# A change to a kernel

A Trainium2 kernel in Tile for eight cores. Each change is traced through the code before it is run; then its result is given, and at the end why.

## The inputs

From the reference program:

~~~python
D_MODEL = 2048
BATCH = 1
SEQ = 256
DEPTH = 2
N_A_LAYERS = DEPTH // 2
N_B_LAYERS = DEPTH - N_A_LAYERS
EPS = 1e-6
GLA_HEADS = 4
GLA_KEY_DIM = D_MODEL // 2
GLA_VAL_DIM = D_MODEL
GLA_HEAD_K = GLA_KEY_DIM // GLA_HEADS
GLA_HEAD_V = GLA_VAL_DIM // GLA_HEADS
GLA_GATE_RANK = 16
GLA_GATE_NORMALIZER = 16.0
GLA_CHUNK = 64
MOBA_HEADS = 16
MOBA_HEAD_DIM = D_MODEL // MOBA_HEADS
MOBA_BLOCK = 256
MOBA_TOPK = 3
MOBA_Q_CHUNK = 32
REL_BUCKETS = 32
REL_MAX_DISTANCE = 128
FFN_HIDDEN = ((8 * D_MODEL // 3 + 255) // 256) * 256
CONV_WIDTH = 3
kernel_name = "yoco_gla_moba_convffn_t5bias"
_drawn_inputs = setup_float32
def setup_float32(seed: int = 0) -> dict:
    key = jax.random.key(0)
    ks = jax.random.split(key, 21)
    f32 = jnp.float32
    def nrm(k, shape, scale):
        return jax.random.normal(k, shape, f32) * scale
    def gain(k, shape):
        return 1.0 + 0.02 * jax.random.normal(k, shape, f32)
    D, KD, VD, R = D_MODEL, GLA_KEY_DIM, GLA_VAL_DIM, GLA_GATE_RANK
    HD = MOBA_HEADS * MOBA_HEAD_DIM
    F = FFN_HIDDEN
    return {
        "x": nrm(ks[0], (BATCH, SEQ, D), 1.0),
        "gla_norm": gain(ks[1], (N_A_LAYERS, D)),
        "gla_w_in": nrm(ks[2], (N_A_LAYERS, D, 2 * KD + 2 * VD), D ** -0.5),
        "gla_gk_w1": nrm(ks[3], (N_A_LAYERS, D, R), D ** -0.5),
        "gla_gk_w2": nrm(ks[4], (N_A_LAYERS, R, KD), R ** -0.5),
        "gla_gk_b": nrm(ks[5], (N_A_LAYERS, KD), 0.1),
        "gla_o_norm": gain(ks[6], (N_A_LAYERS, GLA_HEAD_V)),
        "gla_w_out": nrm(ks[7], (N_A_LAYERS, VD, D), VD ** -0.5),
        "kv_norm": gain(ks[8], (D,)),
        "kv_w": nrm(ks[9], (D, 2 * HD), D ** -0.5),
        "k_norm_w": gain(ks[10], (MOBA_HEAD_DIM,)),
        "moba_norm": gain(ks[11], (N_B_LAYERS, D)),
        "moba_w_q": nrm(ks[12], (N_B_LAYERS, D, HD), D ** -0.5),
        "moba_q_norm": gain(ks[13], (N_B_LAYERS, MOBA_HEAD_DIM)),
        "moba_w_out": nrm(ks[14], (N_B_LAYERS, HD, D), HD ** -0.5),
        "rel_bias": nrm(ks[15], (REL_BUCKETS, MOBA_HEADS), 0.2),
        "ffn_norm": gain(ks[16], (DEPTH, D)),
        "ffn_w_up": nrm(ks[17], (DEPTH, D, 2 * F), D ** -0.5),
        "ffn_conv_w": nrm(ks[18], (DEPTH, CONV_WIDTH, 2 * F), CONV_WIDTH ** -0.5),
        "ffn_conv_b": nrm(ks[19], (DEPTH, 2 * F), 0.02),
        "ffn_w_down": nrm(ks[20], (DEPTH, F, D), F ** -0.5),
    }
def setup_float32(seed=0):
    import zlib
    import numpy as np
    out = dict(_drawn_inputs(seed))
    spreads = {}
    factors = {'gla_o_norm': 4.389,
     'kv_norm': 8.0,
     'k_norm_w': 8.0,
     'moba_norm': 8.0,
     'moba_q_norm': 8.0,
     'ffn_norm': 3.051,
     'ffn_conv_b': 3.02,
     'rel_bias': 3.101}
    for name, (base, spread) in spreads.items():
        noise = np.random.default_rng([zlib.crc32(name.encode()), seed]).standard_normal(out[name].shape)
        drawn = base * np.exp(spread * noise) if base else spread * noise
        out[name] = __import__('jax').numpy.asarray(drawn.astype(out[name].dtype))
    for name, factor in factors.items():
        out[name] = (out[name] * factor).astype(out[name].dtype)
    return out
def setup_inputs():
    return {k: jnp.asarray(v).astype(jnp.bfloat16) for k, v in setup_float32(0).items()}
~~~

## The kernel

This version passes the check below.

~~~python
import math
import ml_dtypes
import numpy as np
import concourse.bass as bass
from concourse import mybir
ACT = mybir.ActivationFunctionType
ALU = mybir.AluOpType
AX = mybir.AxisListType
BF = mybir.dt.bfloat16
F32 = mybir.dt.float32
HF = mybir.dt.float16
G8 = [list(range(8))]
C8 = ("core_a", "core_b", "hbm")
EPS = 1e-6
H = 128
FH = 704
def input_shard_spec():
    return {
        "gla_gk_w2": (None, None, ("core_a", "core_b")),
        "gla_gk_b": (None, ("core_a", "core_b")),
        "gla_o_norm": (None, "hbm"),
        "gla_w_out": (None, None, C8),
        "kv_norm": (C8,),
        "moba_norm": (None, C8),
        "moba_w_q": (None, None, C8),
        "moba_w_out": (None, None, C8),
        "rel_bias": (None, C8),
        "ffn_norm": (None, C8),
    }
def _bucket_table():
    d = np.arange(255, -129, -1)
    n = np.maximum(d, 0)
    large = 16 + (np.log(np.maximum(n, 1).astype(np.float32) / np.float32(16))
                  / np.float32(math.log(8.0)) * np.float32(16)).astype(np.int32)
    large = np.minimum(large, 31)
    b = np.where(n < 16, n, large)
    t = np.zeros((33, 384), np.float32)
    for j in range(384):
        if d[j] < 0:
            t[32, j] = -1e30
        else:
            t[b[j], j] = 1.0
    return t.astype(ml_dtypes.bfloat16)
def kernel(tc, ins, outs):
    nc = tc.nc
    out = outs[0]
    mm = nc.tensor.matmul
    V, S, P = nc.vector, nc.scalar, nc.gpsimd
    oh_d = nc.inline_tensor(_bucket_table(), name="oh_tab")
    pm = np.zeros((8, 8), np.float32)
    for r in range(8):
        pm[r, (r // 2) * 2:(r // 2) * 2 + 2] = 1.0
    pm_d = nc.inline_tensor(pm, name="pair_tab")
    from contextlib import ExitStack
    with ExitStack() as st:
        cst = st.enter_context(tc.sbuf_pool(name="cst", bufs=1))
        wp = st.enter_context(tc.sbuf_pool(name="wp", bufs=1))
        wk = st.enter_context(tc.sbuf_pool(name="wk", bufs=2))
        rcv = st.enter_context(tc.sbuf_pool(name="rcv", bufs=1))
        ps = st.enter_context(tc.psum_pool(name="ps", bufs=1))
        drp = st.enter_context(tc.tile_pool(name="drp", bufs=1, space=bass.MemoryType.DRAM))
        st.enter_context(tc.manual_schedule())
        oall = [rcv.tile([128, 8, 2, H], HF, name=f"oall{i}") for i in range(2)]
        hall = [rcv.tile([128, 8, 2, H], HF, name=f"hall{i}") for i in range(2)]
        o5 = [rcv.tile([128, 8, 2, H], HF, name=f"o5{i}") for i in range(2)]
        hid1 = [rcv.tile([128, 8, 3, H], HF, name=f"hid1{i}") for i in range(2)]
        hid2 = [rcv.tile([128, 8, 3, H], HF, name=f"hid2{i}") for i in range(2)]
        fin = [o5[i][:].bitcast(BF).rearrange("p c m t -> p c (m t)") for i in range(2)]
        dnr = [hid1[i][:].rearrange("p c j t -> p (c j t)")[:, 0:2048].rearrange("p (c f) -> p c f", c=8) for i in range(2)]
        dns = [hid2[i][:].rearrange("p c j t -> p (c j t)")[:, 0:2048].rearrange("p (c f) -> p c f", c=8) for i in range(2)]
        ssr = [rcv.tile([128, 8, 1], F32, name=f"ssr{i}") for i in range(8)]
        idf = cst.tile([128, 128], F32, name="idf")
        P.memset(idf[:], 1.0)
        P.affine_select(out=idf[:], in_=idf[:], pattern=[[1, 128]], compare_op=ALU.is_equal, fill=0.0, base=0, channel_multiplier=-1)
        idb = cst.tile([128, 128], BF, name="idb")
        V.tensor_copy(idb[:], idf[:])
        idh = cst.tile([128, 128], HF, name="idh")
        V.tensor_copy(idh[:], idf[:])
        x = ins["x"]
        xb = wp.tile([128, 5, 2048], BF, name="xb", tag="wd")
        xt = [xb[:, i, :] for i in range(2)]
        xw = [xb[:, 2 + i, :].bitcast(HF).rearrange("p (j t) -> p j t", j=16) for i in range(2)]
        w1 = cst.tile([128, 16, 16], BF, name="w1")
        gnorm = cst.tile([128, 16], BF, name="gnorm")
        for i in range(2):
            nc.scalar.dma_start(out=xt[i], in_=x[0, i * H:(i + 1) * H, :])
            if i == 0:
                nc.scalar.dma_start(out=gnorm[:], in_=ins["gla_norm"][0, :].rearrange("(p j) -> p j", p=128))
                nc.scalar.dma_start(out=w1[:], in_=ins["gla_gk_w1"][0, :, :].rearrange("(p j) r -> p j r", p=128))
        pid = nc.sync.partition_id()
        head = nc.sync.snap(pid // 2)
        w2 = cst.tile([17, 256], BF, name="w2")
        nc.scalar.dma_start(out=w2[0:16, :], in_=ins["gla_gk_w2"][0, :, :])
        nc.scalar.dma_start(out=w2[16:17, :], in_=ins["gla_gk_b"][0:1, :])
        warm = cst.tile([1, 1], F32, name="warm")
        V.memset(warm[:], 0.0)
        S.activation(warm[:], warm[:], ACT.Exp)
        shared = [t[:] for t in (*oall, *hall, *o5, *hid1, *hid2, *ssr)]
        cc = st.enter_context(tc.collective(replica_groups=G8, shared_outs=shared, sems=32))
        sems = list(cc.sems)
        def bcast(dst, src, a2a=False):
            s = sems.pop(0)
            if a2a:
                n = cc.remote_dma_broadcast_einops(dst, src, remote_sem=s, rearrange="R p S f -> S p R f")
            else:
                n = cc.remote_dma_broadcast_einops(dst, src, remote_sem=s, repeat="R p f -> S p R f")
            cc.wait_inc(s, n, acquire=[dst])
        def w8(nm):
            return wp.tile([128, 16, 256], BF, name=nm, tag="w8", bufs=5)
        wi = ins["gla_w_in"]
        def load_in(nm, off):
            t = w8(nm)
            nc.sync.dma_start(out=t[:], in_=wi[0, :, bass.ds(off, 256)].rearrange("(p j) c -> p j c", p=128))
            return t
        wv = wp.tile([128, 16, 272], BF, name="wv", tag="up01")
        nc.sync.dma_start(out=wv[:, :, 0:256], in_=wi[0, :, bass.ds(pid * 256 + 2048, 256)].rearrange("(p j) c -> p j c", p=128))
        wq = load_in("wq", head * 256)
        wkk = load_in("wkk", head * 256 + 1024)
        wg = load_in("wg", pid * 256 + 4096)
        vec = cst.tile([12, 128], BF, name="vec")
        relb = cst.tile([33, 2], BF, name="relb")
        V.memset(relb[:], 1.0)
        oht = cst.tile([33, 384], BF, name="oht")
        pmask = cst.tile([128, 8], F32, name="pmask")
        nc.sync.dma_start(out=pmask[:], in_=pm_d[bass.ds(pid, 1), :].partition_broadcast(128))
        xs = cst.tile([128, 2, 256], BF, name="xs")
        nc.sync.dma_start(out=xs[:], in_=x[0, :, bass.ds(pid * 256, 256)].rearrange("(i p) c -> p i c", p=128))
        cvw = cst.tile([16, FH], BF, name="cvw")
        for au in range(2):
            cs = bass.ds(pid * FH + au * 8 * FH, FH)
            nc.sync.dma_start(out=cvw[au * 8:au * 8 + 6, :], in_=ins["ffn_conv_w"][:, :, cs].rearrange("l t c -> (l t) c"))
            nc.sync.dma_start(out=cvw[au * 8 + 6:au * 8 + 8, :], in_=ins["ffn_conv_b"][:, cs])
        def gate(d, g):
            if g is not None:
                tc.add_manual_dep(d.ins, g.ins.name, mybir.DependencyInfo(mybir.DependencyClass.Sync, mybir.DependencyReason.DATA), reason="pace")
        def load_w8(nm, src, g=None):
            t = w8(nm)
            d = nc.sync.dma_start(out=t[:], in_=src.rearrange("(k p) c -> p k c", p=128))
            gate(d, g)
            return t
        CW = (384, 320)
        def up_tiles(L):
            return {(au, ci): wp.tile([128, 16, 384 if (au, ci) != (1, 1) else 320], BF, name=f"up{L}{au}{ci}", tag=f"up{au}{ci}")
                    for ci in range(2) for au in range(2)}
        def up_piece(L, up, n, g=None):
            ci, au, kh = n // 4, (n // 2) % 2, n % 2
            w = CW[ci]
            src = ins["ffn_w_up"][L, kh * 1024:(kh + 1) * 1024, bass.ds(pid * FH + (au * 8 * FH + ci * 384), w)]
            d = nc.sync.dma_start(out=up[au, ci][:, kh * 8:(kh + 1) * 8, 0:w], in_=src.rearrange("(k p) c -> p k c", p=128))
            gate(d, g)
        def load_down(L, g=None):
            if L == 0:
                t = wp.tile([128, 5, 2048], BF, name="wd0", tag="wd")
                th = th0
                wsrc = ins["ffn_w_down"]
                for j in range(5):
                    d = nc.sync.dma_start(out=t[:, j, :], in_=wsrc[0, bass.ds(pid * FH + j * 128, 128), :])
                    gate(d, g)
                nc.sync.dma_start(out=th[64:128, :], in_=wsrc[0, bass.ds(pid * FH + 640, 64), :])
                return t, th
            t = wp.tile([128, 8, 5, 256], BF, name=f"wd{L}", tag="wd")
            th = wp.tile([128, 8, 256], BF, name=f"wdh{L}", tag="wdh")
            cs = bass.ds(pid * 256, 256)
            for c in range(8):
                d = nc.sync.dma_start(out=t[:, c, :, :], in_=ins["ffn_w_down"][L, c * FH:c * FH + 640, cs].rearrange("(j p) n -> p j n", p=128))
                gate(d, g)
            d = nc.sync.dma_start(out=th[64:128, :, :], in_=ins["ffn_w_down"][L, :, cs].rearrange("(c r) n -> r c n", r=FH)[640:704, :, :])
            return t, th
        onf = cst.tile([128, 128], F32, name="onf")
        V.memset(onf[:], 1.0)
        onb = cst.tile([128, 128], BF, name="onb")
        V.memset(onb[:], 1.0)
        nhalf = cst.tile([128, 1], F32, name="nhalf")
        V.memset(nhalf[:], -0.5)
        th0 = wp.tile([128, 2048], BF, name="wdh0", tag="wdh")
        V.memset(th0[0:64, :], 0.0)
        smask = cst.tile([128, 4, 64], F32, name="smask")
        V.memset(smask[:], 1.0)
        V.memset(smask[:, :, 0:1], 0.0)
        tsb = []
        for i in range(2):
            t = cst.tile([17, 128], HF, name=f"tsb{i}")
            V.memset(t[:], 1.0)
            tsb.append(t)
        def mmt(shape, dt=F32, nm="mm"):
            return ps.tile(shape, dt, name=nm, tag="mm", bufs=5)
        def smt(shape, dt=F32, nm="sm"):
            return ps.tile(shape, dt, name=nm, tag="sm", bufs=3)
        def bc2(ap, n):
            return ap.unsqueeze(1).to_broadcast([128, n, ap.shape[-1]])
        def bcast_col(col, nm):
            dg = wk.tile([128, 128], F32, name="dg", tag="dg")
            V.tensor_scalar(dg[:], idf[:], col, None, ALU.mult)
            p = smt([128, 128], nm="bcp")
            mm(p[:], onf[:], dg[:], start=True, stop=True)
            return p
        P.tensor_copy(wv[:, :, 256:272], w1[:])
        pw = smt([128, 128], nm="pwarm")
        for _ in range(24):
            mm(pw[:], idb[:], idb[:], start=True, stop=True)
        h = cst.tile([128, 2, 256], F32, name="h")
        rtok = []
        for i in range(2):
            ss = wk.tile([128, 1], F32, name="xss")
            S.activation(xb[:, 4, :], xt[i], ACT.Square, accum_out=ss[:])
            for b in range(2):
                pt = ps.tile([128, 8, 128], BF, name="ptr", tag="mm", bufs=5)
                xv = xt[i].rearrange("t (p j) -> t p j", j=16)
                for j in range(8):
                    nc.tensor.transpose(pt[:, j, :], xv[:, :, b * 8 + j], idb[:])
                V.tensor_tensor(xw[i][:, b * 8:(b + 1) * 8, :], pt[:], gnorm[:, b * 8:(b + 1) * 8].unsqueeze(2).to_broadcast([128, 8, 128]), ALU.mult)
            ms = wk.tile([128, 1], F32, name="xms")
            P.tensor_scalar(ms[:], ss[:], 1.0 / 2048, EPS, ALU.mult, ALU.add)
            rs = cst.tile([128, 1], F32, name=f"xrs{i}")
            P.tensor_tensor(rs[:], ms[:], nhalf[:], ALU.pow)
            rtok.append(rs)
        for r0, r1, ap in ((0, 2, ins["gla_o_norm"][0, :]), (6, 8, ins["ffn_norm"][0, :]), (2, 4, ins["kv_norm"][:]),
                           (4, 6, ins["moba_norm"][0, :]), (8, 10, ins["ffn_norm"][1, :]), (10, 11, ins["k_norm_w"][:]),
                           (11, 12, ins["moba_q_norm"][0, :])):
            P.dma_start(out=vec[r0:r1, :], in_=ap.rearrange("(m p) -> m p", p=128))
        P.dma_start(out=relb[0:32, :], in_=ins["rel_bias"][:, :])
        P.dma_start(out=oht[:], in_=oh_d[:, :])
        vt = []
        tkt = []
        for i in range(2):
            p = mmt([128, 272], nm="pv")
            for j in range(16):
                mm(p[:], xw[i][:, j, :], wv[:, j, :], start=(j == 0), stop=(j == 15))
            v = cst.tile([128, 256], HF, name=f"vt{i}", tag=f"gv{i}")
            S.activation(v[:], p[:, 0:256], ACT.Copy, scale=rtok[i][:])
            vt.append(v)
            t = wk.tile([128, 16], HF, name="tkt")
            V.tensor_scalar(t[:], p[:, 256:272], rtok[i][:], None, ALU.mult)
            tkt.append(t)
        for i in range(2):
            pt = smt([16, 128], HF, nm="tps")
            nc.tensor.transpose(pt[:], tkt[i][:], idh[:])
            V.tensor_copy(tsb[i][0:16, :], pt[:])
        def proj_T(w, i, nm, mid=None):
            p = mmt([128, 2, 128], nm=nm)
            for m in range(2):
                for j in range(16):
                    mm(p[:, m, :], w[:, j, m * 128:(m + 1) * 128], xw[i][:, j, :], start=(j == 0), stop=(j == 15))
                if mid is not None and m == 0:
                    mid()
            return p
        gke = []
        pgs = []
        def gk_start():
            for i in range(2):
                pg = smt([128, 2, 128], nm="gkp")
                for m in range(2):
                    mm(pg[:, m, :], w2[:, m * 128:(m + 1) * 128], tsb[i][:], start=True, stop=True)
                e = wk.tile([128, 256], F32, name="gke", tag="s0")
                pgf = pg[:].rearrange("p m t -> p (m t)")
                S.activation(e[:], pgf, ACT.Abs)
                S.activation(e[:], e[:], ACT.Exp, scale=-1.0)
                gke.append(e)
                pgs.append(pgf)
        pqs = [proj_T(wq, 0, "pq", gk_start)]
        rbc = []
        for i in range(2):
            bp = bcast_col(rtok[i][:], "rb")
            rb = cst.tile([128, 128], F32, name=f"rbc{i}", tag=f"gr{i}")
            V.tensor_copy(rb[:], bp[:])
            rbc.append(rb)
        pqs.append(proj_T(wq, 1, "pq"))
        for i in range(2):
            S.activation(gke[i][:], gke[i][:], ACT.Ln, bias=1.0)
        fq, fi, fe, dch = [], [], [], []
        for i in range(2):
            ls = wk.tile([128, 256], F32, name="gkls", tag="s1")
            V.scalar_tensor_tensor(ls[:], pgs[i], 0.0, gke[i][:], ALU.min, ALU.subtract)
            b = wk.tile([128, 4, 64], F32, name="gkb", tag="s2")
            V.tensor_tensor_scan(b[:].rearrange("p c t -> p (c t)"), smask[:].rearrange("p c t -> p (c t)"), ls[:], 0.0, ALU.mult, ALU.add)
            d = wk.tile([128, 4, 64], F32, name="gkd", tag="s3")
            V.tensor_tensor(d[:], b[:, :, 63:64].to_broadcast([128, 4, 64]), b[:], ALU.subtract)
            eb = wk.tile([128, 2, 128], F32, name=f"eb{i}", tag="s5")
            S.activation(eb[:].rearrange("p m (c t) -> p (m c) t", c=2), b[:], ACT.Exp, scale=1.0 / 16)
            en = wk.tile([128, 2, 128], F32, name=f"en{i}", tag="s6")
            S.activation(en[:].rearrange("p m (c t) -> p (m c) t", c=2), b[:], ACT.Exp, scale=-1.0 / 16)
            ee = wk.tile([128, 2, 128], F32, name=f"ee{i}", tag="s7")
            S.activation(ee[:].rearrange("p m (c t) -> p (m c) t", c=2), d[:], ACT.Exp, scale=1.0 / 16)
            dc = cst.tile([128, 2, 2], F32, name=f"dc{i}")
            V.tensor_copy(dc[:], eb[:].rearrange("p m (c t) -> p m c t", c=2)[:, :, :, 63])
            rb2 = bc2(rbc[i][:], 2)
            V.scalar_tensor_tensor(eb[:], eb[:], 1.0 / 16, rb2, ALU.mult, ALU.mult)
            P.tensor_tensor(en[:], en[:], rb2, ALU.mult)
            P.tensor_tensor(ee[:], ee[:], rb2, ALU.mult)
            fq.append(eb)
            fi.append(en)
            fe.append(ee)
            dch.append(dc)
        qd, KA, KB = [], [], []
        KE = cst.tile([128, 2, 128], F32, name="KE", tag="g0")
        QX = cst.tile([128, 2, 128], F32, name="QX", tag="g1")
        for i in range(2):
            pq = pqs[i]
            q = cst.tile([128, 2, 128], F32, name=f"qd{i}")
            V.tensor_tensor(q[:], pq[:], fq[i][:], ALU.mult)
            qd.append(q)
            if i == 1:
                P.tensor_copy(QX[:, :, 0:64], q[:, :, 0:64])
                P.tensor_tensor(QX[:, :, 64:128], q[:, :, 64:128], dch[1][:, :, 0:1].to_broadcast([128, 2, 64]), ALU.mult)
        for i in range(2):
            pk = proj_T(wkk, i, "pk")
            ka = cst.tile([128, 2, 128], F32, name=f"KA{i}", tag=f"ga{i}")
            kb = cst.tile([128, 2, 128], F32, name=f"KB{i}")
            V.memset(ka[:, :, 64:128], 0.0)
            V.tensor_tensor(ka[:, :, 0:64], pk[:, :, 0:64], fi[i][:, :, 0:64], ALU.mult)
            V.tensor_tensor(kb[:, :, 64:128], pk[:, :, 64:128], fi[i][:, :, 64:128], ALU.mult)
            V.tensor_tensor(kb[:, :, 0:64], pk[:, :, 0:64], fe[i][:, :, 0:64], ALU.mult)
            if i == 0:
                V.tensor_tensor(KE[:, :, 64:128], pk[:, :, 64:128], fe[i][:, :, 64:128], ALU.mult)
                P.tensor_tensor(KE[:, :, 0:64], kb[:, :, 0:64], dch[0][:, :, 1:2].to_broadcast([128, 2, 64]), ALU.mult)
            KA.append(ka)
            KB.append(kb)
        vecs = cst.tile([128, 12], F32, name="vecs")
        qnw = cst.tile([128, 1], F32, name="qnw")
        onw = cst.tile([128, 2], F32, name="onw")
        def small_vecs():
            pvv = smt([128, 12], BF, nm="pvec")
            nc.tensor.transpose(pvv[:], vec[:], idb[0:12, 0:12])
            V.tensor_copy(vecs[:], pvv[:])
            V.tensor_scalar(qnw[:], vecs[:, 11:12], 128.0 ** -0.5, None, ALU.mult)
            V.tensor_scalar(onw[:], vecs[:, 0:2], 0.5, None, ALU.mult)
            for i in range(2):
                pxs = smt([128, 2, 128], BF, nm="pxs")
                for m in range(2):
                    nc.tensor.transpose(pxs[:, m, :], xs[:, i, m * 128:(m + 1) * 128], idb[:])
                V.tensor_copy(h[:, :, i * H:(i + 1) * H], pxs[:])
        bias = cst.tile([128, 2, 256], BF, name="bias")
        skew = cst.tile([128, 2, 384], BF, name="skew", tag="ga0")
        def build_bias():
            rbl = cst.tile([33, 2, 128], BF, name="rbl")
            V.tensor_copy(rbl[:], relb[:].unsqueeze(2).to_broadcast([33, 2, 128]))
            for hd in range(2):
                pb = smt([128, 384], nm="pb")
                mm(pb[:], rbl[:, hd, :], oht[:], start=True, stop=True)
                V.tensor_copy(skew[:, hd, :], pb[:])
        def load_bias():
            scr = drp.tile([2, 128 * 384], BF, name="scr")
            nc.sync.dma_start(out=scr[:, :].rearrange("h (q j) -> q h j", j=384), in_=skew[:])
            nc.sync.dma_start(out=bias[:], in_=scr[:, 127:127 + 128 * 383].rearrange("h (q j) -> q h j", j=383)[:, :, 0:256])
        def gla_scores(i):
            p = mmt([128, 2, 128], nm="pS")
            for j in range(2):
                mm(p[:, 0, 0:64], KA[i][:, j, :], qd[i][:, j, 0:64], start=(j == 0), stop=(j == 1))
            for j in range(2):
                mm(p[:, 0, 64:128], KB[i][:, j, :], qd[i][:, j, 64:128], start=(j == 0), stop=(j == 1))
            a = cst.tile([128, 128], HF, name=f"att{i}")
            S.copy(a[:], p[:, 0, :])
            P.affine_select(out=a[:], in_=a[:], pattern=[[1, 128]], compare_op=ALU.is_ge, fill=0.0, base=0, channel_multiplier=-1)
            ax = None
            if i == 1:
                for j in range(2):
                    mm(p[:, 1, :], KE[:, j, :], QX[:, j, :], start=(j == 0), stop=(j == 1))
                ax = cst.tile([128, 128], HF, name="attx")
                S.copy(ax[:], p[:, 1, :])
            return a, ax
        def gla_out(i, a, ax):
            p = mmt([128, 2, 128], nm="pO")
            for m in range(2):
                if i == 1:
                    mm(p[:, m, :], vt[0][:, m * 128:(m + 1) * 128], ax[:], start=True, stop=False)
                mm(p[:, m, :], vt[i][:, m * 128:(m + 1) * 128], a[:], start=(i == 0), stop=True)
            sq = wk.tile([128, 2, 128], BF, name="osq", tag="s3")
            S.activation(sq[:], p[:], ACT.Square)
            return p, sq
        def col_sum(sq, nm):
            p = smt([128, 1], nm="cs")
            for m in range(2):
                mm(p[:], sq[:, m, :], onb[:, 0:1], start=(m == 0), stop=(m == 1))
            r = wk.tile([128, 1], F32, name="csr")
            d = V.tensor_copy(r[:], p[:])
            return r, d
        ssi = [0]
        def send_ss(rd):
            r, _ = rd
            t = ssr[ssi[0]]
            ssi[0] += 1
            bcast(t[:], r[:])
            return t
        def proj_g(pgt, i, m):
            for j in range(16):
                mm(pgt[:, m, :], wg[:, j, m * 128:(m + 1) * 128], xw[i][:, j, :], start=(j == 0), stop=(j == 15))
        def gla_gate(pgt, p, i):
            g = wk.tile([128, 2, 128], F32, name="gg", tag="s0")
            V.tensor_tensor(g[:], pgt[:], bc2(rbc[i][:], 2), ALU.mult)
            e = wk.tile([128, 2, 128], F32, name="ge", tag="s1")
            S.activation(e[:], g[:], ACT.Tanh, scale=0.5)
            V.scalar_tensor_tensor(e[:], e[:], 1.0, g[:], ALU.add, ALU.mult)
            o = wk.tile([128, 2, 128], F32, name="og", tag="s4")
            for m in range(2):
                V.scalar_tensor_tensor(o[:, m, :], e[:, m, :], onw[:, m:m + 1], p[:, m, :], ALU.mult, ALU.mult)
            return o
        def gla_rstd(sr):
            tmp = wk.tile([128, 8], F32, name="ptmp")
            V.tensor_tensor(tmp[:], sr[:].rearrange("p r o -> p (r o)"), pmask[:], ALU.mult)
            s1 = wk.tile([128, 1], F32, name="ps1")
            V.reduce_sum(s1[:], tmp[:], AX.X)
            V.tensor_scalar(s1[:], s1[:], 1.0 / 512, EPS, ALU.mult, ALU.add)
            P.tensor_tensor(s1[:], s1[:], nhalf[:], ALU.pow)
            return s1
        def gla_send(s1, o, i):
            bp = bcast_col(s1[:], "ob")
            pl = wk.tile([128, 2, 128], HF, name="opl", tag="s7")
            d = V.tensor_tensor(pl[:], o[:], bc2(bp[:], 2), ALU.mult)
            bcast(oall[i][:].rearrange("p c m t -> p c (m t)"), pl[:].rearrange("p m t -> p (m t)"))
            return d
        pgA = mmt([128, 2, 128], nm="pgt")
        proj_g(pgA, 0, 0)
        small_vecs()
        aA, _ = gla_scores(0)
        proj_g(pgA, 0, 1)
        pA, sqA = gla_out(0, aA, None)
        aB, axB = gla_scores(1)
        oA = gla_gate(pgA, pA, 0)
        rA = col_sum(sqA, "o")
        srA = send_ss(rA)
        pgB = mmt([128, 2, 128], nm="pgt")
        proj_g(pgB, 1, 0)
        pB, sqB = gla_out(1, aB, axB)
        s1A = gla_rstd(srA)
        proj_g(pgB, 1, 1)
        rB = col_sum(sqB, "o")
        srB = send_ss(rB)
        dA = gla_send(s1A, oA, 0)
        oB = gla_gate(pgB, pB, 1)
        s1B = gla_rstd(srB)
        dB = gla_send(s1B, oB, 1)
        wo = load_w8("wo", ins["gla_w_out"][0, :, :])
        up0 = up_tiles(0)
        for n in range(4):
            up_piece(0, up0, n)
        up_piece(0, up0, 4, rA[1])
        up_piece(0, up0, 5, dA)
        up_piece(0, up0, 6, dB)
        cw = cst.tile([128, 6, 16], F32, name="cw")
        pcw = smt([128, 6, 16], BF, nm="pcw")
        for j in range(5):
            nc.tensor.transpose(pcw[:, j, :], cvw[:, j * 128:(j + 1) * 128], idb[0:16, 0:16])
        pcw2 = smt([128, 2, 16], BF, nm="pcw2")
        nc.tensor.transpose(pcw2[:, 0, :], cvw[:, 576:704], idb[0:16, 0:16])
        nc.tensor.transpose(pcw2[0:64, 1, :], cvw[:, 640:704], idb[0:16, 0:16])
        V.tensor_copy(cw[:, 0:5, 0:8], pcw[:, 0:5, 0:8])
        V.tensor_scalar(cw[:, 0:5, 8:16], pcw[:, 0:5, 8:16], 0.5, None, ALU.mult)
        V.tensor_copy(cw[0:64, 5, 0:8], pcw2[0:64, 1, 0:8])
        V.tensor_scalar(cw[64:128, 5, 0:8], pcw2[64:128, 0, 8:16], 0.5, None, ALU.mult)
        def resid_send(p, i, sends):
            sl = slice(i * H, (i + 1) * H)
            V.tensor_tensor(h[:, :, sl], p, h[:, :, sl], ALU.add)
            first = None
            for n, (dst, vi) in enumerate(sends):
                pl = wk.tile([128, 2, 128], HF, name="hpl", tag="s6" if n == 0 else "s5")
                S.activation(pl[:, 0, :], h[:, 0, sl], ACT.Copy, scale=vecs[:, vi:vi + 1])
                d = V.tensor_scalar(pl[:, 1, :], h[:, 1, sl], vecs[:, vi + 1:vi + 2], None, ALU.mult)
                first = first or d
                bcast(dst[:].rearrange("p c m t -> p c (m t)"), pl[:].rearrange("p m t -> p (m t)"))
            sq = wk.tile([128, 2, 128], BF, name="hsq", tag="s7")
            S.activation(sq[:], h[:, :, sl], ACT.Square)
            return sq, d
        def out_proj(w, src, i, nm, mid=None):
            p = mmt([128, 2, 128], nm=nm)
            for m in range(2):
                for k in range(16):
                    mm(p[:, m, :], w[:, k, m * 128:(m + 1) * 128], src[i][:, k // 2, k % 2, :], start=(k == 0), stop=(k == 15))
                if mid is not None and m == 0:
                    mid()
            return p
        def tok_stat(ssx):
            s1 = wk.tile([128, 1], F32, name="ts1", bufs=4)
            V.reduce_sum(s1[:], ssx[:].rearrange("p r o -> p (r o)"), AX.X)
            V.tensor_scalar(s1[:], s1[:], 1.0 / 2048, EPS, ALU.mult, ALU.add)
            return s1
        def tok_rstd(ms):
            rs = wk.tile([128, 1], F32, name="trs", bufs=4)
            P.tensor_tensor(rs[:], ms[:], nhalf[:], ALU.pow)
            return rs
        build_bias()
        ssx = [None, None]
        pa = out_proj(wo, oall, 0, "pwo")
        sqa, gA = resid_send(pa[:], 0, [(hall[0], 6)])
        def ss_a():
            ssx[0] = send_ss(col_sum(sqa, "h"))
        pb_ = out_proj(wo, oall, 1, "pwo", ss_a)
        sqb, gB = resid_send(pb_[:], 1, [(hall[1], 6)])
        hbuf = cst.tile([128, 11, 2 + 256], HF, name="hbuf")
        V.memset(hbuf[:, :, 0:2], 0.0)
        class Up:
            def __init__(self, L, i, up, send):
                self.L, self.i, self.up, self.send = L, i, up, send
                self.rb = wk.tile([128, 128], F32, name="frb", tag="frb")
                self.pay = [wk.tile([128, 3, 128], HF, name=f"hp{k}", tag=f"s{4 + k}") for k in range(2)]
                self.lo = 2 + i * H
                self.pend = None
                self.last = None
                self.ps = {}
            def stats(self):
                rs = tok_rstd(tok_stat(ssx[self.i]))
                bp = bcast_col(rs[:], "fb")
                S.copy(self.rb[:], bp[:])
            def wcol(self, j, au, t):
                L = self.L
                if j == 5:
                    au = 0
                c = au * 8 + (L * 3 + t if t < 3 else 6 + L)
                return cw[:, j, c:c + 1]
            def mm(self, j, hook=None):
                i, up = self.i, self.up
                p = mmt([128, 2, 128], nm="pup")
                ci, o = j // 3, (j % 3) * 128
                na = 2 if j < 5 else 1
                for au in range(na):
                    w = 128
                    for k in range(16):
                        mm(p[:, au, :], up[au, ci][:, k, o:o + w], hall[i][:, k // 2, k % 2, :], start=(k == 0), stop=(k == 15))
                    if hook is not None and au == 0:
                        hook()
                self.ps[j] = p
            def ew(self, j):
                lo = self.lo
                na = 2 if j < 5 else 1
                p = self.ps[j]
                acc = wk.tile([128, 2, 128], F32, name="acc", tag=f"s{j % 2}")
                hb = hbuf[:, 2 * j:2 * j + na, :]
                V.tensor_tensor(hb[:, :, lo:lo + H], p[:, 0:na, :], bc2(self.rb[:], na), ALU.mult)
                for au in range(na):
                    S.activation(acc[:, au, :], hb[:, au, lo:lo + H], ACT.Identity, bias=self.wcol(j, au, 3), scale=self.wcol(j, au, 2))
                self.flush()
                for t in (1, 0):
                    for au in range(na):
                        V.scalar_tensor_tensor(acc[:, au, :], hb[:, au, lo - 2 + t:lo - 2 + t + H], self.wcol(j, au, t), acc[:, au, :], ALU.mult, ALU.add)
                si = wk.tile([128, 2, 128], F32, name="si", tag="s2")
                if j < 5:
                    S.activation(si[:, 0, :], acc[:, 0, :], ACT.Tanh, scale=0.5)
                else:
                    S.activation(si[64:128, 0, :], acc[0:64, 0, :], ACT.Tanh, scale=0.5)
                    S.activation(si[64:128, 1, :], acc[0:64, 0, :], ACT.Copy)
                self.pend = (j, acc, si)
            def flush(self):
                if self.pend is None:
                    return
                j, acc, si = self.pend
                self.pend = None
                dst = self.pay[j // 3][:, j % 3, :]
                if j < 5:
                    V.scalar_tensor_tensor(si[:, 1, :], si[:, 0, :], 1.0, acc[:, 0, :], ALU.add, ALU.mult)
                    self.last = P.tensor_tensor(dst, si[:, 1, :], acc[:, 1, :], ALU.mult)
                else:
                    V.memset(dst[0:64, :], 0.0)
                    V.scalar_tensor_tensor(si[64:128, 1, :], si[64:128, 0, :], 1.0, si[64:128, 1, :], ALU.add, ALU.mult)
                    self.last = V.tensor_tensor(dst[64:128, :], si[64:128, 1, :], acc[64:128, 0, :], ALU.mult)
                if self.send and j in (2, 5):
                    dstb = (hid1 if j == 2 else hid2)[self.i]
                    bcast(dstb[:].rearrange("p c j t -> p c (j t)"), self.pay[j // 3][:].rearrange("p j t -> p (j t)"))
        uA, uB = Up(0, 0, up0, False), Up(0, 1, up0, False)
        csb = []
        def ss_b():
            csb.append(col_sum(sqb, "h"))
            ssx[1] = send_ss(csb[-1])
            if len(csb) == 1:
                up_piece(0, up0, 7, csb[0][1])
                load_bias()
        def run_up(seq):
            prev = None
            for u, j, hook in seq:
                u.mm(j, hook)
                if prev is not None:
                    prev[0].ew(prev[1])
                prev = (u, j)
            prev[0].ew(prev[1])
        def uh_copy():
            V.tensor_copy(up0[0, 1][:, :, 320:384], up0[1, 1][:, :, 256:320])
        def stats_a():
            uA.stats()
            lw["wd"] = load_down(0)
            lw["kvk"] = load_w8("wkvk", ins["kv_w"][:, bass.ds(pid * 256, 256)])
            lw["kvv"] = load_w8("wkvv", ins["kv_w"][:, bass.ds(pid * 256 + 2048, 256)])
            lw["qq"] = load_w8("wqq", ins["moba_w_q"][0, :, :])
            lw["mo"] = load_w8("wmo", ins["moba_w_out"][0, :, :])
        lw = {}
        run_up([(uA, 0, ss_b), (uA, 1, stats_a), (uA, 2, uB.stats), (uB, 0, None), (uB, 1, None), (uB, 2, None),
                (uA, 3, uh_copy), (uB, 3, None), (uA, 4, None), (uA, 5, None), (uB, 4, None), (uB, 5, uA.flush)])
        (wd, wdh), wkvk, wkvv, wqq, wmo = (lw[k] for k in ("wd", "kvk", "kvv", "qq", "mo"))
        up1 = up_tiles(1)
        uA.flush()
        uB.flush()
        def down0(u, i, hook=None):
            d = None
            for c in range(8):
                p = mmt([128, 2, 128], nm="pdn")
                for m in range(2):
                    n0 = c * 256 + m * 128
                    for j in range(6):
                        l = wd[:, j, n0:n0 + 128] if j < 5 else wdh[:, n0:n0 + 128]
                        mm(p[:, m, :], l, u.pay[j // 3][:, j % 3, :], start=(j == 0), stop=(j == 5))
                pf = p[:].rearrange("p m t -> p (m t)")
                if c % 2:
                    d = V.tensor_copy(dns[i][:, c, :], pf)
                else:
                    S.copy(dns[i][:, c, :], pf)
                if c == 3 and hook is not None:
                    hook()
            bcast(dnr[i], dns[i], a2a=True)
            return d
        def sum8(i):
            p = mmt([128, 2, 128], nm="ps8")
            for r in range(8):
                mm(p[:].rearrange("p m t -> p (m t)"), idh[:], dnr[i][:, r, :], start=(r == 0), stop=(r == 7))
            return p
        for n in range(4):
            up_piece(1, up1, n)
        kA = down0(uA, 0)
        st2 = {}
        def hookD():
            p = sum8(0)
            st2[0] = resid_send(p[:], 0, [(hall[0], 2), (oall[0], 4)])
        kB = down0(uB, 1, hookD)
        ssx[0] = send_ss(col_sum(st2[0][0], "h"))
        kn = cst.tile([128, 2, 256], HF, name="kn", tag="g0")
        vm = [None, None]
        qn = [None, None]
        rsx = [None, None]
        etx = [None, None]
        def pr(p, o, w, src, i):
            for k in range(16):
                mm(p[:, o:o + 256], src[i][:, k // 2, k % 2, :], w[:, k, :], start=(k == 0), stop=(k == 15))
        def stat(i):
            ms = tok_stat(ssx[i])
            rsx[i] = tok_rstd(ms)
            etx[i] = wk.tile([128, 1], F32, name="et")
            V.tensor_scalar(etx[i][:], ms[:], EPS, None, ALU.mult)
        def pvm(i):
            pv = mmt([128, 256], nm="pmv")
            pr(pv, 0, wkvv, hall, i)
            v = cst.tile([128, 256], HF, name=f"vm{i}", tag=f"gv{i}")
            S.activation(v[:], pv[:], ACT.Copy, scale=rsx[i][:])
            vm[i] = v
        def squares(p, o):
            ss = wk.tile([128, 2], F32, name=f"qss{o}")
            sq = wk.tile([128, 128], BF, name="qsq", tag="s0")
            for a in range(2):
                S.activation(sq[:], p[:, o + a * 128:o + (a + 1) * 128], ACT.Square, accum_out=ss[:, a:a + 1])
            return ss
        def norm(i, p, o, ss):
            V.tensor_scalar(ss[:], ss[:], 1.0 / 128, etx[i][:], ALU.mult, ALU.add)
            P.tensor_tensor(ss[:], ss[:], nhalf[:].to_broadcast([128, 2]), ALU.pow)
            y = wk.tile([128, 2, 128], HF, name="qy", tag="s5" if o else "s6")
            V.tensor_tensor(y[:], p[:, o:o + 256].rearrange("p (a f) -> p a f", a=2), ss[:].unsqueeze(2).to_broadcast([128, 2, 128]), ALU.mult)
            return y
        def norm_T(i, y, isk):
            pt = smt([128, 2, 128], HF, nm="qkT")
            for a in range(2):
                nc.tensor.transpose(pt[:, a, :], y[:, a, :], idh[:])
            if isk:
                V.tensor_scalar(kn[:, :, i * H:(i + 1) * H], pt[:], vecs[:, 10:11], None, ALU.mult)
            else:
                qn[i] = cst.tile([128, 2, 128], HF, name=f"qn{i}", tag=f"gr{i}")
                V.tensor_scalar(qn[i][:], pt[:], qnw[:], None, ALU.mult)
        def scores(i):
            ns = 128 * (i + 1)
            p = mmt([128, 2, ns], nm="psc")
            nm = wk.tile([128, 2], F32, name="nmx")
            pe = wk.tile([128, 2, 256], BF, name="pe", tag="s2")
            sm = wk.tile([128, 2], F32, name="psum")
            for hd in range(2):
                mm(p[:, hd, :], qn[i][:, hd, :], kn[:, hd, 0:ns], start=True, stop=False)
                mm(p[:, hd, :], idb[:], bias[:, hd, 256 - ns:256], start=False, stop=True)
                V.tensor_reduce(nm[:, hd:hd + 1], p[:, hd, :], AX.X, ALU.max, negate=True)
                S.activation(pe[:, hd, 0:ns], p[:, hd, :], ACT.Exp, bias=nm[:, hd:hd + 1], accum_out=sm[:, hd:hd + 1])
            return pe, sm
        def soft_T(i, pesm):
            pe, sm = pesm
            ns = 128 * (i + 1)
            ptt = smt([128, 2, 2, 128], BF, nm="ptt")
            pts = wk.tile([128, 2, 2, 128], BF, name="pts", tag="s3")
            for hd in range(2):
                V.reciprocal(sm[:, hd:hd + 1], sm[:, hd:hd + 1])
                V.tensor_scalar(pe[:, hd, 0:ns], pe[:, hd, 0:ns], sm[:, hd:hd + 1], None, ALU.mult)
                for s in range(i + 1):
                    nc.tensor.transpose(ptt[:, hd, s, :], pe[:, hd, s * 128:(s + 1) * 128], idb[:])
                S.copy(pts[:, hd, 0:i + 1, :], ptt[:, hd, 0:i + 1, :])
            return pts
        def attn_out(i, pts):
            po = mmt([128, 2, 128], nm="pmo")
            for hd in range(2):
                for s in range(i + 1):
                    mm(po[:, hd, :], vm[s][:, hd * 128:(hd + 1) * 128], pts[:, hd, s, :], start=(s == 0), stop=(s == i))
            pl = wk.tile([128, 2, 128], HF, name="mopl", tag="s4")
            d = V.tensor_copy(pl[:], po[:])
            bcast(o5[i][:].rearrange("p c m t -> p c (m t)"), pl[:].rearrange("p m t -> p (m t)"))
            return d
        pqA = mmt([128, 512], nm="pqk")
        pr(pqA, 256, wkvk, hall, 0)
        ksA = squares(pqA, 256)
        p = sum8(1)
        st2[1] = resid_send(p[:], 1, [(hall[1], 2), (oall[1], 4)])
        stat(0)
        kyA = norm(0, pqA, 256, ksA)
        pr(pqA, 0, wqq, oall, 0)
        qsA = squares(pqA, 0)
        cs1 = col_sum(st2[1][0], "h")
        ssx[1] = send_ss(cs1)
        up_piece(1, up1, 4, cs1[1])
        up_piece(1, up1, 5, cs1[1])
        qyA = norm(0, pqA, 0, qsA)
        pvm(0)
        norm_T(0, kyA, True)
        pqB = mmt([128, 512], nm="pqk")
        pr(pqB, 256, wkvk, hall, 1)
        ksB = squares(pqB, 256)
        norm_T(0, qyA, False)
        stat(1)
        kyB = norm(1, pqB, 256, ksB)
        pr(pqB, 0, wqq, oall, 1)
        qsB = squares(pqB, 0)
        peA = scores(0)
        norm_T(1, kyB, True)
        qyB = norm(1, pqB, 0, qsB)
        pvm(1)
        tA = soft_T(0, peA)
        norm_T(1, qyB, False)
        mA = attn_out(0, tA)
        up_piece(1, up1, 6, mA)
        peB = scores(1)
        tB = soft_T(1, peB)
        mB = attn_out(1, tB)
        up_piece(1, up1, 7, mB)
        pa = out_proj(wmo, o5, 0, "pmw")
        sqa, gA = resid_send(pa[:], 0, [(hall[0], 8)])
        pb_ = out_proj(wmo, o5, 1, "pmw", ss_a)
        sqb, gB = resid_send(pb_[:], 1, [(hall[1], 8)])
        wd1, wdh1 = load_down(1, gB)
        uA, uB = Up(1, 0, up1, True), Up(1, 1, up1, True)
        h3t = oall[0][:].bitcast(F32).rearrange("p c m t -> p (c m t)")[:, 0:512].rearrange("p (i f) -> p i f", i=2)
        def h3_tok():
            for i in range(2):
                pt = smt([128, 256], nm="h3p")
                for m in range(2):
                    nc.tensor.transpose(pt[:, m * 128:(m + 1) * 128], h[:, m, i * H:(i + 1) * H], idf[:])
                S.copy(h3t[:, i, :], pt[:])
        def uh_copy1():
            V.tensor_copy(up1[0, 1][:, :, 320:384], up1[1, 1][:, :, 256:320])
        run_up([(uA, 0, ss_b), (uA, 1, uA.stats), (uA, 2, None), (uA, 3, uB.stats), (uA, 4, uh_copy1), (uA, 5, h3_tok)]
               + [(uB, j, uA.flush if j == 1 else None) for j in range(6)])
        uB.flush()
        for i in range(2):
            fo = o5[i][:].bitcast(BF).rearrange("p c m t -> p (c m t)")
            for q in range(2):
                w = 128
                p = mmt([128, w], nm="pfd")
                n = 0
                for j in range(6):
                    for c in range(8):
                        ht = (hid1 if j < 3 else hid2)[i][:, c, j % 3, :]
                        if j < 5:
                            l, r = ht, wd1[:, c, j, q * w:(q + 1) * w]
                        else:
                            l, r = ht[64:128, :], wdh1[64:128, c, q * w:(q + 1) * w]
                        mm(p[:], l, r, start=(n == 0), stop=(n == 47))
                        n += 1
                ob = wk.tile([128, w], BF, name="ob", tag="s4")
                V.tensor_tensor(ob[:], p[:], h3t[:, i, q * w:(q + 1) * w], ALU.add)
                dst = fo[:, q * 1024:(q + 1) * 1024].rearrange("p (c f) -> p c f", c=8)
                bcast(dst, ob[:])
                nc.sync.dma_start(out=out[0, i * H:(i + 1) * H, :].rearrange("t (c a f) -> t c a f", c=8, a=2)[:, :, q, :], in_=dst)
~~~

## The check

Each version is built for the chip and then run in the instruction-level simulator with its race detector on. The run must end, and the outputs must be finite and agree with the reference within bounds. A version can fail by a data race, a semaphore race, a deadlock, NaN or inf, wrong values, a read of memory that it has not written, or a refusal by the build. The simulator fills memory that was never written with NaN and refuses most reads of bytes that still belong to an earlier tile. Tile gives a tile its slot at its first write; tiles of one tag take their slots in the order in which the code first writes them, while other ready work may be reordered; a deadlock over slots is found when the kernel is built.

## Change 1, to the kernel above

~~~diff
--- before.py
+++ after.py
@@ -82,8 +82,9 @@
         xw = [xb[:, 2 + i, :].bitcast(HF).rearrange("p (j t) -> p j t", j=16) for i in range(2)]
         w1 = cst.tile([128, 16, 16], BF, name="w1")
         gnorm = cst.tile([128, 16], BF, name="gnorm")
-        for i in range(2):
-            nc.scalar.dma_start(out=xt[i], in_=x[0, i * H:(i + 1) * H, :])
+        nc.sync.dma_start(out=xt[0], in_=x[0, 0:H, :])
+        nc.scalar.dma_start(out=xt[1], in_=x[0, H:2 * H, :])
+        for i in range(2):
             if i == 0:
                 nc.scalar.dma_start(out=gnorm[:], in_=ins["gla_norm"][0, :].rearrange("(p j) -> p j", p=128))
                 nc.scalar.dma_start(out=w1[:], in_=ins["gla_gk_w1"][0, :, :].rearrange("(p j) r -> p j r", p=128))
@@ -342,7 +343,7 @@
             scr = drp.tile([2, 128 * 384], BF, name="scr")
             nc.sync.dma_start(out=scr[:, :].rearrange("h (q j) -> q h j", j=384), in_=skew[:])
             nc.sync.dma_start(out=bias[:], in_=scr[:, 127:127 + 128 * 383].rearrange("h (q j) -> q h j", j=383)[:, :, 0:256])
-        def gla_scores(i):
+        def gla_scores(i, mid=None):
             p = mmt([128, 2, 128], nm="pS")
             for j in range(2):
                 mm(p[:, 0, 0:64], KA[i][:, j, :], qd[i][:, j, 0:64], start=(j == 0), stop=(j == 1))
@@ -352,6 +353,8 @@
             S.copy(a[:], p[:, 0, :])
             P.affine_select(out=a[:], in_=a[:], pattern=[[1, 128]], compare_op=ALU.is_ge, fill=0.0, base=0, channel_multiplier=-1)
             ax = None
+            if mid is not None:
+                mid()
             if i == 1:
                 for j in range(2):
                     mm(p[:, 1, :], KE[:, j, :], QX[:, j, :], start=(j == 0), stop=(j == 1))
@@ -414,18 +417,21 @@
         aA, _ = gla_scores(0)
         proj_g(pgA, 0, 1)
         pA, sqA = gla_out(0, aA, None)
-        aB, axB = gla_scores(1)
         oA = gla_gate(pgA, pA, 0)
-        rA = col_sum(sqA, "o")
-        srA = send_ss(rA)
+        cA = []
+        def mid_a():
+            cA.append(col_sum(sqA, "o"))
+            cA.append(send_ss(cA[0]))
+        aB, axB = gla_scores(1, mid_a)
+        rA, srA = cA
         pgB = mmt([128, 2, 128], nm="pgt")
         proj_g(pgB, 1, 0)
         pB, sqB = gla_out(1, aB, axB)
         s1A = gla_rstd(srA)
+        dA = gla_send(s1A, oA, 0)
         proj_g(pgB, 1, 1)
         rB = col_sum(sqB, "o")
         srB = send_ss(rB)
-        dA = gla_send(s1A, oA, 0)
         oB = gla_gate(pgB, pB, 1)
         s1B = gla_rstd(srB)
         dB = gla_send(s1B, oB, 1)
@@ -530,7 +536,8 @@
                 self.flush()
                 for t in (1, 0):
                     for au in range(na):
-                        V.scalar_tensor_tensor(acc[:, au, :], hb[:, au, lo - 2 + t:lo - 2 + t + H], self.wcol(j, au, t), acc[:, au, :], ALU.mult, ALU.add)
+                        E = P if (au == 1 and t == 0) else V
+                        E.scalar_tensor_tensor(acc[:, au, :], hb[:, au, lo - 2 + t:lo - 2 + t + H], self.wcol(j, au, t), acc[:, au, :], ALU.mult, ALU.add)
                 si = wk.tile([128, 2, 128], F32, name="si", tag="s2")
                 if j < 5:
                     S.activation(si[:, 0, :], acc[:, 0, :], ACT.Tanh, scale=0.5)
@@ -581,7 +588,7 @@
             lw["mo"] = load_w8("wmo", ins["moba_w_out"][0, :, :])
         lw = {}
         run_up([(uA, 0, ss_b), (uA, 1, stats_a), (uA, 2, uB.stats), (uB, 0, None), (uB, 1, None), (uB, 2, None),
-                (uA, 3, uh_copy), (uB, 3, None), (uA, 4, None), (uA, 5, None), (uB, 4, None), (uB, 5, uA.flush)])
+                (uA, 3, uh_copy), (uA, 4, None), (uA, 5, None), (uB, 3, None), (uB, 4, uA.flush), (uB, 5, None)])
         (wd, wdh), wkvk, wkvv, wqq, wmo = (lw[k] for k in ("wd", "kvk", "kvv", "qq", "mo"))
         up1 = up_tiles(1)
         uA.flush()
@@ -600,7 +607,7 @@
                     d = V.tensor_copy(dns[i][:, c, :], pf)
                 else:
                     S.copy(dns[i][:, c, :], pf)
-                if c == 3 and hook is not None:
+                if c == 4 and hook is not None:
                     hook()
             bcast(dnr[i], dns[i], a2a=True)
             return d
@@ -625,7 +632,7 @@
         etx = [None, None]
         def pr(p, o, w, src, i):
             for k in range(16):
-                mm(p[:, o:o + 256], src[i][:, k // 2, k % 2, :], w[:, k, :], start=(k == 0), stop=(k == 15))
+                mm(p[:], src[i][:, k // 2, k % 2, :], w[:, k, :], start=(k == 0), stop=(k == 15))
         def stat(i):
             ms = tok_stat(ssx[i])
             rsx[i] = tok_rstd(ms)
@@ -641,13 +648,13 @@
             ss = wk.tile([128, 2], F32, name=f"qss{o}")
             sq = wk.tile([128, 128], BF, name="qsq", tag="s0")
             for a in range(2):
-                S.activation(sq[:], p[:, o + a * 128:o + (a + 1) * 128], ACT.Square, accum_out=ss[:, a:a + 1])
+                S.activation(sq[:], p[:, a * 128:(a + 1) * 128], ACT.Square, accum_out=ss[:, a:a + 1])
             return ss
         def norm(i, p, o, ss):
             V.tensor_scalar(ss[:], ss[:], 1.0 / 128, etx[i][:], ALU.mult, ALU.add)
             P.tensor_tensor(ss[:], ss[:], nhalf[:].to_broadcast([128, 2]), ALU.pow)
             y = wk.tile([128, 2, 128], HF, name="qy", tag="s5" if o else "s6")
-            V.tensor_tensor(y[:], p[:, o:o + 256].rearrange("p (a f) -> p a f", a=2), ss[:].unsqueeze(2).to_broadcast([128, 2, 128]), ALU.mult)
+            V.tensor_tensor(y[:], p[:].rearrange("p (a f) -> p a f", a=2), ss[:].unsqueeze(2).to_broadcast([128, 2, 128]), ALU.mult)
             return y
         def norm_T(i, y, isk):
             pt = smt([128, 2, 128], HF, nm="qkT")
@@ -691,13 +698,14 @@
             d = V.tensor_copy(pl[:], po[:])
             bcast(o5[i][:].rearrange("p c m t -> p c (m t)"), pl[:].rearrange("p m t -> p (m t)"))
             return d
-        pqA = mmt([128, 512], nm="pqk")
-        pr(pqA, 256, wkvk, hall, 0)
-        ksA = squares(pqA, 256)
+        pkA = mmt([128, 256], nm="pk")
+        pr(pkA, 256, wkvk, hall, 0)
+        ksA = squares(pkA, 256)
         p = sum8(1)
         st2[1] = resid_send(p[:], 1, [(hall[1], 2), (oall[1], 4)])
         stat(0)
-        kyA = norm(0, pqA, 256, ksA)
+        kyA = norm(0, pkA, 256, ksA)
+        pqA = mmt([128, 256], nm="pq")
         pr(pqA, 0, wqq, oall, 0)
         qsA = squares(pqA, 0)
         cs1 = col_sum(st2[1][0], "h")
@@ -707,12 +715,13 @@
         qyA = norm(0, pqA, 0, qsA)
         pvm(0)
         norm_T(0, kyA, True)
-        pqB = mmt([128, 512], nm="pqk")
-        pr(pqB, 256, wkvk, hall, 1)
-        ksB = squares(pqB, 256)
+        pkB = mmt([128, 256], nm="pk")
+        pr(pkB, 256, wkvk, hall, 1)
+        ksB = squares(pkB, 256)
         norm_T(0, qyA, False)
         stat(1)
-        kyB = norm(1, pqB, 256, ksB)
+        kyB = norm(1, pkB, 256, ksB)
+        pqB = mmt([128, 256], nm="pq")
         pr(pqB, 0, wqq, oall, 1)
         qsB = squares(pqB, 0)
         peA = scores(0)
~~~

### Trace

1. The diff, hunk by hunk.
 - `xt[0]` is loaded on `nc.sync`, `xt[1]` on `nc.scalar`, both before `gnorm` and `w1`; tile `xb` (tag `wd`).
 - `gla_scores` gains `mid`, called after `P.affine_select`.
 - GLA order: `gla_gate(pgA, pA, 0)` precedes `gla_scores(1, mid_a)`; `col_sum` and `send_ss` run inside `mid_a`; `gla_send(s1A, oA, 0)` precedes `proj_g(pgB, 1, 1)`, so its semaphore is popped earlier.
 - In `Up.ew`, the `au == 1, t == 0` tap goes to GpSimd.
 - The layer 0 `run_up` list becomes A3 A4 A5 B3 B4 B5, with `uA.flush` in B4.
 - `down0` calls its hook at `c == 4`.
 - `pr`, `squares` and `norm` drop the column offset; `pqk` [128,512] becomes `pk` and `pq` [128,256], tag `mm`.

2. x load. Does every byte of `xt` still have a writer? `x[0, 0:H, :]` fills `xb[:, 0, :]` and `x[0, H:2 * H, :]` fills `xb[:, 1, :]`, as the loop did. The regions are disjoint, so two issuing queues do not meet. The readers `S.activation(xb[:, 4, :], xt[i], ...)` and the transposes depend on the tile's writes, and Tile places a completion wait per producer. The remaining loop still loads `gnorm` and `w1` once, at `i == 0`. Closed.

3. `mid` in `gla_scores(1)`. The tile `p` is live across `mid_a`. `mid_a` takes `smt([128,1])`, tag `sm`, and no `mm` slot, so nothing waits on `p`. Its operand `sqA` was written in `gla_out(0)`, earlier in the code. `rA, srA = cA` unpacks two entries: the pair from `col_sum` and the `ssr` tile. `rA[1]` is the copy instruction, which `up_piece(0, up0, 4, rA[1])` expects.
 The later `KE` matmuls write `p[:, 1, :]` in the bank that `S.copy(a[:], p[:, 0, :])` reads. Could that collide? Both are accesses to one tile by two engines, and the bank-level tracking orders them. Their `start` clears written bits only, and the first half is already final.

4. `gla_gate` moved up. It reads `pgA` (both halves done by `proj_g(pgA, 0, 1)`), `pA`, `rbc[0]` and `onw` (written in `small_vecs`). All precede it. The `mm` tiles are still taken as pgt, pS, pO, pS, pgt, pO, and `pgA` and `pA` now fall free sooner. Tags `s0`, `s1`, `s4` get the same sequence of tiles. `sqA` and `sqB` take the two slots of `s3` after the last read of the `gkd` tiles.

5. `gla_send(s1A, oA, 0)` moved up. Can the exchange deadlock? Semaphore order was srA, srB, dA and is now srA, dA, srB, identically on all cores since the same program builds each. `s1A` needs `srA`, whose send is issued in `mid_a`; no core makes that send depend on `srB` or `dA`. Each broadcast keeps its own semaphore through `sems.pop(0)`, and the total number is unchanged, so 32 still suffices. `opl` takes a tag `s7` slot; the `ee` tiles were last read in the `KB`/`KE` products. In `sm`, `bcp` comes before the second `cs`, and each is drained by an instruction that does not need the next. TensorE may stall on the statistic before `proj_g(pgB, 1, 1)`, but that product is no input of the statistic.

6. The GpSimd tap. Operands: `hb` (fp16, SBUF), `self.wcol(j, 1, 0)` (fp32 [128,1], SBUF), `acc[:, 1, :]` (fp32, SBUF). No operand is in PSUM, which the Trainium skill's PSUM page forbids to GpSimd. For `j == 5`, `na` is 1, so the half-partition case never gets there. Ordering: ScalarE writes `acc[:, 1]`, VectorE applies t=1, GpSimd t=0, and then `flush` reads it with `P.tensor_tensor`. The engine changes carry tracked dependencies, and each GpSimd core stays on its own partitions. Is `scalar_tensor_tensor` accepted on this engine? The Trainium skill does not say; its GPSIMD page states that elementwise work there is slower, not that this form is barred. This stays as a residual risk of a refusal.

7. The new `run_up` order, by hand, with two slots each for `si` (`s2`) and the `acc` tags.
 - ew A2 leaves A2 pending. ew B0 takes the other `si` slot; B1 and B2 reuse it as B0 and B1 are flushed. After ew B2, A2 and B2 hold both `si` slots and both `s0` slots.
 - ew A3: `acc` from `s1` (A1, B1 already flushed), flushes A2, `si` takes A2's slot.
 - ew A4: `acc` in `s0` takes A2's slot beside B2; flushes A3; `si` takes A3's slot.
 - ew A5: `s1` free; flushes A4; `si` takes A4's slot. B2 is still pending, which leaves one working slot, enough each time.
 - mm B4 runs its hook after `au == 0`: A5 has had its `ew` (run after mm B3), so `uA.flush` finishes it.
 - ew B3: flushes B2. B4 and B5 follow singly. The closing `uA.flush()` finds nothing and `uB.flush()` does B5.
 A strict rotation would make `si` B1 wait for A2, held until ew A3; but that prefix is identical in the passing kernel, which builds, so slots come from whatever is free. No cycle.

8. Data order in that list. `uB` reads `hbuf` columns 128 and 129 for the same j, written by `uA` of that j: A3, A4, A5 all precede B3. `uh_copy` runs inside A3, after `up0[1,1]` is loaded by pieces 6 and 7; its columns 320:384 are used only at j=5. Piece 7 is issued in `ss_b`, inside A0. The `pay` tiles occupy two slots each of `s4` and `s5`, one per `Up`, and `down0(uA, 0)` reads them after their writes.

9. `c == 4`. At the hook, chunks 0 to 4 of `dns[1]` are evacuated and `sum8(0)` waits for `dnr[0]`, sent at the end of `down0(uA, 0)`. The loop goes to 7, so the hook runs exactly once.

10. Projections. `pr` now writes `p[:]`: [128,256], matching the 256 weight columns, 1 KiB in one bank. `pvm` passes a [128,256] tile with o=0, so it is unchanged. `squares` reads 0:128 and 128:256. `norm` reshapes 256 to (2,128), and `o` still picks `s5` for k and `s6` for q. `pkA` feeds `ksA`/`kyA`, `pqA` feeds `qsA`/`qyA`, and likewise for B; no name is read before its definition. In `mm`: pkA, ps8, pqA, pmv, pkB, pqB, psc. At `scores(0)` only `pqB` and `psc` need be live, with `pkB` released by `kyB`, under five. Separate tiles also keep a `start` from touching a neighbouring group.

11. Weighing. The reorderings close on backward dependencies and free slots, and the narrower tiles have consistent shapes. The riskiest new access is the GpSimd tap into `acc[:, 1, :]`; its ordering closes on `self.last = P.tensor_tensor(dst, si[:, 1, :], acc[:, 1, :], ALU.mult)` and the tracked tile, while its acceptance by the build is not shown. The forecast is a pass, with a build refusal as the main alternative.

Verdict before the run: it passes the check (chance of passing: 73 in 100).

### Result

The version was refused by the build.

~~~text
ValueError: I-957: Engine Pool is invalid for TensorScalarPtr instruction. Must be DVE. A scalar_tensor_tensor runs only on the Vector engine (DVE), and the compiler refuses the program. Use nc.vector.scalar_tensor_tensor
~~~

## Trying a fix

Step 6 left this refusal open: the message's Pool engine and TensorScalarPtr are E.scalar_tensor_tensor with E = P, at au == 1, t == 0. GpSimd needs a form the kernel already builds there: tensor_tensor multiply by the broadcast weight, then add; si[:, 1, :], free until the flush, holds the product.

~~~diff
--- before.py
+++ after.py
@@ -535,9 +535,12 @@
                     S.activation(acc[:, au, :], hb[:, au, lo:lo + H], ACT.Identity, bias=self.wcol(j, au, 3), scale=self.wcol(j, au, 2))
                 self.flush()
+                si = wk.tile([128, 2, 128], F32, name="si", tag="s2")
                 for t in (1, 0):
                     for au in range(na):
-                        E = P if (au == 1 and t == 0) else V
-                        E.scalar_tensor_tensor(acc[:, au, :], hb[:, au, lo - 2 + t:lo - 2 + t + H], self.wcol(j, au, t), acc[:, au, :], ALU.mult, ALU.add)
-                si = wk.tile([128, 2, 128], F32, name="si", tag="s2")
+                        if au == 1 and t == 0:
+                            P.tensor_tensor(si[:, 1, :], hb[:, 1, lo - 2:lo - 2 + H], self.wcol(j, 1, 0).to_broadcast([128, H]), ALU.mult)
+                            P.tensor_tensor(acc[:, 1, :], si[:, 1, :], acc[:, 1, :], ALU.add)
+                        else:
+                            V.scalar_tensor_tensor(acc[:, au, :], hb[:, au, lo - 2 + t:lo - 2 + t + H], self.wcol(j, au, t), acc[:, au, :], ALU.mult, ALU.add)
                 if j < 5:
                     S.activation(si[:, 0, :], acc[:, 0, :], ACT.Tanh, scale=0.5)
~~~

Every scalar_tensor_tensor is on VectorE again, while the tap stays on GpSimd. No tile or byte is added: si is first written earlier, yet still after self.flush() frees the older one, and the flush overwrites si[:, 1, :] only after the tracked add. New is a GpSimd product of fp16 and fp32 inputs, which the build might refuse. A fault hidden behind the first refusal is the other risk; the rest of the trace closes, so a pass is likely. Chance of passing: 83 in 100.

The patched version passed the check.

The run confirms that the build accepts the GpSimd product of fp16 and fp32 inputs and the add, and the check passes; the patched version was not run on a chip. The printed kernel calls `tensor_tensor` on `P` only with `ALU.mult` and `ALU.pow`, so the add was new there too, not only the product of mixed dtypes. The patch cures the fault and keeps the tap on GpSimd, giving up the single fused instruction for two. Putting this tap back on `V` would be another place to mend, but would drop that part of the change. No run tested the other hunks alone.

## Why change 1 failed

The message gives the deciding rule: an instruction has to be one that its engine accepts, wherever its operands lie. Before the change these lines were protected because both taps of this loop, `t` = 1 and `t` = 0, were issued as `V.scalar_tensor_tensor`. At `j == 5`, `na` is 1, so the tap that moved is taken for `j` from 0 to 4 and the half-partition case was never touched.

On a chip. The build refuses this version, so no program exists and nothing reaches a chip.

The trace in hindsight. Step 6 reached the right line and asked the right question, "Is `scalar_tensor_tensor` accepted on this engine?", then left it as "a residual risk of a refusal", and step 11 still forecast a pass. The memory of the operands was checked in full, but the engine and instruction pair was not settled.

The printed kernel held a hint. Every `scalar_tensor_tensor` in it is on `V`, while its compute instructions on `P` are `tensor_tensor`, `tensor_scalar`, `tensor_copy`, `memset` and `affine_select`. That pattern is not proof, but the Pool `scalar_tensor_tensor` of the diff is a pair that the printed kernel never uses.

Step 7 says the `si` prefix "is identical in the passing kernel". That holds for the first seven entries of `run_up`, and the patched version passed with the new order after them. It writes `si` earlier within `ew`, but still after `self.flush()`, so the slot account of step 7 carries over.

To carry over. When a change moves an instruction to another engine, check that the engine accepts that very instruction, apart from where its operands lie. `tensor_tensor` running on Pool does not show that `scalar_tensor_tensor` does.
